# A change to a kernel

A Trainium2 kernel in raw Bass. Each change is traced through the code before it is run; then its result is given, and at the end why.

## The inputs

From the reference program:

~~~python
D_MODEL = 1024
BATCH = 1
SEQ = 2048
DEPTH = 1
C_CONV = 512
CONV_WIDTH = 31
N_HEADS = 8
HEAD_DIM = 64
H_IDX = 8
D_IDX = 64
TOPK_MAX = 256
Q_BLOCK = 128
D_FF = 2816
N_BRANCH = 2
RMS_EPS = 1e-6
LN_EPS = 1e-5
IN_SIZES = (2 * C_CONV, N_HEADS * HEAD_DIM, HEAD_DIM, HEAD_DIM, H_IDX * D_IDX, D_IDX, H_IDX, N_BRANCH * D_MODEL)
N_IN = 2 * C_CONV + N_HEADS * HEAD_DIM + 2 * HEAD_DIM + H_IDX * D_IDX + D_IDX + H_IDX + N_BRANCH * D_MODEL
kernel_name = "hybrid_conformer_conv_dsa_gated_block"
_drawn_inputs = setup_inputs
def setup_inputs(seed: int = 0) -> dict:
    key = jax.random.key(seed)
    ks = jax.random.split(key, 20)
    f32 = jnp.float32
    def nrm(k, shape, fan_in):
        return jax.random.normal(k, shape, f32) * (fan_in ** -0.5)
    def gain(k, shape):
        return 1.0 + 0.02 * jax.random.normal(k, shape, f32)
    return {
        "x": jax.random.normal(ks[0], (BATCH, SEQ, D_MODEL), f32),
        "norm_mix": gain(ks[1], (DEPTH, D_MODEL)),
        "w_in": nrm(ks[2], (DEPTH, D_MODEL, N_IN), D_MODEL),
        "b_gate": 0.02 * jax.random.normal(ks[3], (DEPTH, N_BRANCH * D_MODEL), f32),
        "conv_w": nrm(ks[4], (DEPTH, CONV_WIDTH, C_CONV), CONV_WIDTH),
        "conv_b": 0.02 * jax.random.normal(ks[5], (DEPTH, C_CONV), f32),
        "conv_ln_g": gain(ks[6], (DEPTH, C_CONV)),
        "conv_ln_b": 0.02 * jax.random.normal(ks[7], (DEPTH, C_CONV), f32),
        "w_conv_out": nrm(ks[8], (DEPTH, C_CONV, D_MODEL), C_CONV),
        "w_attn_out": nrm(ks[9], (DEPTH, N_HEADS * HEAD_DIM, D_MODEL), N_HEADS * HEAD_DIM),
        "w_out": nrm(ks[10], (DEPTH, D_MODEL, D_MODEL), D_MODEL),
        "norm_ffn": gain(ks[11], (DEPTH, D_MODEL)),
        "w_ffn_gate": nrm(ks[12], (DEPTH, D_MODEL, D_FF), D_MODEL),
        "w_ffn_up": nrm(ks[13], (DEPTH, D_MODEL, D_FF), D_MODEL),
        "w_ffn_down": nrm(ks[14], (DEPTH, D_FF, D_MODEL), D_FF),
        "norm_final": gain(ks[15], (D_MODEL,)),
    }
def setup_inputs(seed=0):
    import zlib
    import numpy as np
    out = dict(_drawn_inputs(seed))
    spreads = {}
    factors = {'b_gate': 8.0,
     'conv_b': 4.221,
     'conv_ln_g': 6.853,
     'conv_ln_b': 8.0,
     'norm_ffn': 4.074,
     'norm_final': 2.862}
    for name, (base, spread) in spreads.items():
        noise = np.random.default_rng([zlib.crc32(name.encode()), seed]).standard_normal(out[name].shape)
        drawn = base * np.exp(spread * noise) if base else spread * noise
        out[name] = __import__('jax').numpy.asarray(drawn.astype(out[name].dtype))
    for name, factor in factors.items():
        out[name] = (out[name] * factor).astype(out[name].dtype)
    return out
~~~

## The kernel

This version passes the check below. Parts that the changes do not touch are left out, as marked.

~~~python
import concourse.bass as bass
from concourse import mybir
from concourse.bass import ds
from contextlib import ExitStack
def build_block(nc, A):
    f32, f32r = mybir.dt.float32, mybir.dt.float32r
    ALU, ACT, AX = mybir.AluOpType, mybir.ActivationFunctionType, mybir.AxisListType
    P = 128
    SEQ, D = A["x"].shape[1], A["x"].shape[2]
    CC = A["conv_b"].shape[1]
    TAPS = A["conv_w"].shape[1]
    DFF = A["w_ffn_gate"].shape[2]
    HEADS, DH, TOPK = 8, 64, 256
    RMS_EPS, LN_EPS = 1e-6, 1e-5
    ROWS = 512
    GROUPS = SEQ // ROWS
    RT = ROWS // P
    KD = D // P
    KC = CC // P
    NF = DFF // P
    PARTS = [8, 8, 6]
    assert sum(PARTS) == NF
    ROUNDS = TOPK // 8
    MARK = -3.0e38
    MASKED = -3.0e37
    BIG = 1.0e30
    COL_A, COL_GT = 0, CC
    COL_Q = 2 * CC
    COL_KV = COL_Q + HEADS * DH
    COL_QI = COL_KV + 2 * DH
    COL_KIWI = COL_QI + HEADS * DH
    COL_GA = COL_KIWI + DH + HEADS
    COL_GB = COL_GA + D
    N_CONV, N_Q, N_GATE, N_CO = 2 * KC, 2 * HEADS * DH // P, KD, KC
    A_CONV, A_Q = 0, N_CONV
    A_KV = A_Q + N_Q
    A_KIWI = A_KV + 1
    A_GB = A_KIWI + 1
    A_GA = A_GB + N_GATE
    A_CO = A_GA + N_GATE
    LEN = {"A": A_CO + N_CO, "C": HEADS * DH // P + KD, "F": 3 * NF}
    ORDER = [("A", 0), ("C", 0)]
# ... lines 43 to 45 left out
    BASE, TOTAL = {}, 0
    for ph in ORDER:
        BASE[ph] = TOTAL
        TOTAL += LEN[ph[0]]
        assert LEN[ph[0]] % 2 == 0
    def blocks(g):
        return range(RT * g, RT * g + RT)
    def picks(b):
        return (b + 1) * P > TOPK
    def units(b):
        n = (b + 1) * P
        return [(s, min(512, n - s)) for s in range(0, n, 512)]
    IDX_UNITS = [sum(HEADS * len(units(b)) for b in blocks(g) if picks(b)) for g in range(GROUPS)]
    PICKED = [sum(picks(b) for b in blocks(g)) for g in range(GROUPS)]
# ... lines 60 to 68 left out
    gb_dram = nc.dram_tensor("gate_b_scratch", (GROUPS, P, KD, ROWS), f32, kind="Internal").ap()
    ma_dram = nc.dram_tensor("conv_branch_scratch", (GROUPS, P, KD, ROWS), f32, kind="Internal").ap()
    x1_dram = nc.dram_tensor("x1_scratch", (GROUPS, P, RT, D), f32, kind="Internal").ap()
    qs_dram = nc.dram_tensor("q_scratch", (GROUPS, P, HEADS, ROWS), f32, kind="Internal").ap()
    ctx = ExitStack()
    with ctx:
        def sb(name, shape, dt):
            return ctx.enter_context(nc.sbuf_tensor(name, shape, dt))
        def region(first, second):
            with nc.sbuf_tensor(*first) as a:
                pass
            return a, sb(*second)
        def sem(name):
            return ctx.enter_context(nc.semaphore(name))
        attn, HT = region(("attn", [P, 2 * KD * ROWS], f32), ("HT", [P, 2, KD, ROWS], f32r))
        GAIN = attn[:, 6 * ROWS:8 * ROWS]
        NY = attn[:, KD * ROWS:2 * KD * ROWS].rearrange("p (t d) -> p t d", t=RT)
        att = attn[:, 0:4 * ROWS].rearrange("p (j n) -> p j n", j=4)
        rsb = attn[:, 4 * ROWS:4 * ROWS + 2 * P].rearrange("p (s n) -> p s n", s=2)
        bcs = attn[:, 4 * ROWS + 2 * P:4 * ROWS + 4 * P].rearrange("p (s n) -> p s n", s=2)
        probs, HF = region(("probs", [P, 2, 2, SEQ], f32), ("HF", [P, 2, KD, ROWS], f32r))
        XR, QS = region(("XR", [P, RT, D], f32), ("QS", [P, HEADS, ROWS], f32r))
        YS, QI = region(("YS", [P, RT, D], f32), ("QI", [P, HEADS, ROWS], f32r))
        M = QI[:, :, :].rearrange("p (m a) n -> p m (a n)", m=2)
        ATS = QI[:, :, :].rearrange("p (m a) n -> p m a n", m=2)
        KH = sb("KH", [P, SEQ], f32r)
        KL = sb("KL", [P, SEQ], f32r)
        IH = sb("IH", [P, SEQ], f32r)
        IL = sb("IL", [P, SEQ], f32r)
        VV = sb("VV", [P, 2, SEQ // P, DH], f32r)
        WH = sb("WH", [P, 2, 1024], f32r)
        WL = sb("WL", [P, 2, 1024], f32r)
        RAW = sb("RAW", [P, 2, 1024], f32)
        TMP, PT = region(("TMP", [P, 4, 512], f32), ("PT", [P, 2, 2, 512], f32r))
        W = sb("W", [P, KC * (ROWS + TAPS - 1) + KC * ROWS + KD * ROWS], f32)
        XT = W[:, 0:RT * D].rearrange("p (t d) -> p t d", t=RT)
        XN = W[:, RT * D:(RT + 2) * D].rearrange("p (t d) -> p t d", t=2)
        W_USED = (RT + 2) * D
        GW = ROWS + TAPS - 1
        GLU = W[:, 0:KC * GW].rearrange("p (c n) -> p c n", c=KC)
        ACC = W[:, KC * GW:KC * GW + KC * ROWS].rearrange("p (c n) -> p c n", c=KC)
        SGA = W[:, KC * GW + KC * ROWS:].rearrange("p (c n) -> p c n", c=KD)
        SC = W[:, 0:RT * SEQ].rearrange("p (t n) -> p t n", t=RT)
        GB = W[:, 0:KD * ROWS].rearrange("p (c n) -> p c n", c=KD)
        MA = W[:, KD * ROWS:2 * KD * ROWS].rearrange("p (c n) -> p c n", c=KD)
        HIST = sb("HIST", [P, KC, TAPS - 1], f32)
        ident = sb("ident", [P, P], f32)
        identr = sb("identr", [P, P], f32r)
        meanm = sb("meanm", [P, P], f32)
        ones = sb("ones", [P, DH], f32)
        upper = sb("upper", [P, P], f32)
        dist = sb("dist", [P, 512], f32)
        vrow = W[0:44, W_USED + CC:W_USED + CC + P]
        vcol = sb("vcol", [P, 44], f32)
        cwrow = W[0:TAPS, W_USED:W_USED + CC]
        cw = sb("cw", [P, KC, 32], f32)
        wi = sb("wi", [P, RT, HEADS], f32)
        ssq = sb("ssq", [P, 4, 8], f32)
        m8 = sb("m8", [P, 8], f32)
        mx = sb("mx", [P, 2, 2], f32)
        den = sb("den", [P, 2, 2], f32)
        rs = sb("rs", [P, 2, 2], f32)
        PS = ctx.enter_context(nc.psum_tensor("PS", [P, 8, 512], f32))
        V_MIX, V_FFN, V_BG, V_CB, V_LG, V_LB = 0, 8, 16, 32, 36, 40
        w_in_slot = [sem("w_arrived0"), sem("w_arrived1")]
        w_hi, w_lo, w_used = sem("w_hi"), sem("w_lo"), sem("w_used")
        consts_in, consts_pool, vec_psum, vec_ready = sem("consts_in"), sem("consts_pool"), sem("vec_psum"), sem("vec_ready")
        identr_ready = sem("identr_ready")
        dstep, astep, gstep = sem("dve_step"), sem("act_step"), sem("pool_step")
        x_in, ssq_done, rstd_done, sqrt_done = sem("x_in"), sem("ssq_done"), sem("rstd_done"), sem("sqrt_done")
        xn_ready, xn_used, t_hi, t_ready = sem("xn_ready"), sem("xn_used"), sem("t_hi"), sem("t_ready")
        sig_done, glu_done, conv_step, conv_free = sem("sig_done"), sem("glu_done"), sem("conv_step"), sem("conv_free")
        q_hi, q_free = sem("q_hi"), sem("q_free")
        kv_copied, kv_psum, v_hi, v_ready = sem("kv_copied"), sem("kv_psum"), sem("v_hi"), sem("v_ready")
        acc_ready, mean_psum, sq_done, var_psum, ln_sqrt, ln_ready = (sem("acc_ready"), sem("mean_psum"), sem("sq_done"),
                                                                      sem("var_psum"), sem("ln_sqrt"), sem("ln_ready"))
        xc_ready, sw_done, sw_hi, sw_ready = sem("xc_ready"), sem("sw_done"), sem("sw_hi"), sem("sw_ready")
        gate_free, gb_stage, gb_out, ma_done, ma_out = sem("gate_free"), sem("gb_stage"), [sem("gb_out0"), sem("gb_out1")], sem("ma_done"), [sem("ma_out0"), sem("ma_out1")]
        qs_out, qs_in = sem("qs_out"), sem("qs_in")
        idx_psum, idx_relu, idx_sum = sem("idx_psum"), sem("idx_relu"), sem("idx_sum")
        tk_max, tk_rep = sem("topk_max"), sem("topk_replaced")
        m_ready, s_psum, max_done, exp_done = sem("mask_ready"), sem("s_psum"), sem("max_done"), sem("exp_done")
        pt_psum, pt_hi, pt_ready, pt_used = sem("pt_psum"), sem("pt_hi"), sem("pt_ready"), sem("pt_used")
        rsb_ready, pv_psum, bc_done, att_done = sem("rsb_ready"), sem("pv_psum"), sem("bc_copied"), sem("att_done")
        at_hi, at_ready = sem("at_hi"), sem("at_ready")
        gm_in, mg_sum, mg_hi, mg_ready = sem("gates_in"), sem("merged_sum"), sem("merged_hi"), sem("merged_ready")
        xr_in, wo_psum, x1_done, x1_out = sem("xr_in"), sem("wo_psum"), sem("x1_done"), sem("x1_out")
        x1_in, sg_done, up_done, h_prod, h_hi, h_ready = sem("x1_in"), sem("silu_done"), sem("up_copied"), sem("h_product"), sem("h_hi"), sem("h_ready")
        y_psum, y_copied, y_added, ny_done = sem("y_psum"), sem("y_copied"), sem("y_added"), sem("ny_done")
        gain_in, f_ssq, f_rstd, f_scaled, f_gained, y_out = sem("gain_in"), sem("f_ssq"), sem("f_rstd"), sem("f_scaled"), sem("f_gained"), sem("y_out")
        def s_bank(b, head):
            return 2 * (head % 2) if len(units(b)) <= 2 else 0
        def halves(b):
            mid = min(b + 1, 2 * ((b + 3) // 4))
            return [(0, mid), (mid, b + 1)]
        PT_END = []
        for b in range(SEQ // P):
            for j in range(HEADS // 2):
                PT_END.append((PT_END[-1] if PT_END else 0) + (b + 2) // 2)
        def att_j(j):
            return att[:, j, 0:ROWS]
        block = ctx.enter_context(nc.Block())
        @block.sync
        def _(sp):
            def load(c, slot, dst, src):
                if not isinstance(c, int) or c >= 2:
                    sp.wait_ge(w_lo, c - 1)
                sp.dma_start(dst, src).then_inc(w_in_slot[slot], 16)
            def cols(slot, k):
                return RAW[:, slot, :].rearrange("p (k n) -> p k n", k=k)
            def store_rows(g):
                for i, t in enumerate(range(RT - 1, -1, -1)):
                    sp.wait_ge(f_gained, RT * g + i + 1)
                    sp.dma_start(out_v[:, RT * g + t, :], NY[:, t, :]).then_inc(y_out, 16)
            for ph, g in ORDER:
                c0 = BASE[ph, g]
                if ph == "A":
# ... lines 186 to 188 left out
                    for col, at, n in ((COL_Q, A_Q, 4), (COL_QI, A_Q + 4, 4)):
                        with sp.Fori(0, n // 2) as i:
                            for u in range(2):
                                load(c0 + at + u + 2 * i, u, cols(u, KD), win_v[:, :, ds(col + P * u + 2 * P * i, P)])
# ... lines 193 to 232 left out
        def _(pool):
            steps = [0]
            def chained(ins):
                steps[0] += 1
                ins.then_inc(gstep, 1)
                pool.wait_ge(gstep, steps[0])
            def lo(c, slot):
                pool.wait_ge(w_hi, c + 1)
                nc.gpsimd.tensor_tensor(out=WL[:, slot, :], in0=RAW[:, slot, :], in1=WH[:, slot, :].bitcast(f32),
                                        op=ALU.subtract).then_inc(w_lo, 1)
            def lo_run(c0, n):
                with pool.Fori(0, n // 2) as i:
                    for u in range(2):
                        lo(c0 + u + 2 * i, u)
# ... lines 247 to 256 left out
            def hidden(n, base_h, up_to):
                pass
            h_done = 0
            y_done = 0
            for ph, g in ORDER:
# ... lines 262 to 265 left out
                for n in PARTS:
                    base_h = h_done
                    def product(j):
                        s = j % 2
                        pool.wait_ge(sg_done, base_h + j + 1)
                        pool.wait_ge(up_done, base_h + j + 1)
                        nc.gpsimd.tensor_tensor(out=TMP[:, s, :], in0=TMP[:, s, :], in1=TMP[:, 2 + s, :],
                                                op=ALU.mult).then_inc(h_prod, 1)
                    def h_lo(j):
                        pool.wait_ge(h_hi, base_h + j + 1)
                        nc.gpsimd.tensor_tensor(out=HT[:, 1, j, :], in0=TMP[:, j % 2, :], in1=HT[:, 0, j, :].bitcast(f32),
                                                op=ALU.subtract).then_inc(h_ready, 1)
                    def add_row(i):
                        t, half = RT - 1 - i // 2, i % 2
                        pool.wait_ge(y_copied, y_done // 2 + i // 2 + 1)
                        xr = XR[:, t, 512 * half:512 * half + 512]
                        nc.gpsimd.tensor_tensor(out=xr, in0=xr, in1=YS[:, t, 512 * half:512 * half + 512],
                                                op=ALU.add).then_inc(y_added, 1)
                    last_part = c0 + 3 * n == BASE[ph, g] + LEN["F"]
                    if c0 == BASE[ph, g]:
# ... lines 286 to 326 left out
        def _(act):
            def hi(c, slot):
                if isinstance(c, int) and c >= TOTAL:
                    return
                half = (c // 2 if isinstance(c, int) else None)
                act.wait_ge(w_in_slot[slot], hi_wait(c, slot))
                if not isinstance(c, int) or c >= 2:
                    act.wait_ge(w_used, c - 1)
                nc.scalar.activation(WH[:, slot, :], RAW[:, slot, :], ACT.Copy).then_inc(w_hi, 1)
            def hi_wait(c, slot):
                return (c - slot) * 8 + 16
            def used(c):
                act.wait_ge(w_used, c + 1)
# ... lines 340 to 346 left out
            N_CONSTS = 7
            n_step = [0]
            def row_ssq(t, src, dst, done):
                nc.scalar.activation(PS[:, 2 * t:2 * t + 2, :].rearrange("p a n -> p (a n)"), src, ACT.Square, accum_out=dst).then_inc(done, 1)
            idx_done, head_done, pt_done, pair_done, h_done, y_done = 0, 0, 0, 0, 0, 0
            norms, parts = 0, 0
# ... lines 353 to 365 left out
            def transposed_hi(dst, vec, n):
                act.wait_ge(xn_used, RT * (n + 1))
                if n == 0:
                    act.wait_ge(vec_ready, 1)
                for k in range(KD):
                    nc.scalar.activation(dst[:, 0, k, :], PS[:, k, :], ACT.Copy,
                                         scale=vcol[:, vec + k:vec + k + 1]).then_inc(t_hi, 1)
            for ph, g in ORDER:
                c0 = BASE[ph, g]
                if ph == "A":
# ... lines 376 to 412 left out
                    for j, (dst, c) in enumerate(((KH, c0 + A_KV), (IH, c0 + A_KIWI))):
# ... lines 414 to 417 left out
                        nc.scalar.activation(TMP[:, 2 + j, :], PS[:, 4 + j, :], ACT.Copy,
                                             scale=1.0 if j == 0 else HEADS ** -0.5).then_inc(kv_copied, 1)
                        hi(c + 2, c % 2)
                    for d in range(KD):
# ... lines 422 to 471 left out
                    for b in blocks(g):
                        if not picks(b):
                            continue
                        for h in range(HEADS):
                            for s, w in units(b):
                                act.wait_ge(idx_psum, idx_done + 1)
                                if idx_done >= 4:
                                    act.wait_ge(idx_sum, idx_done - 3)
                                nc.scalar.activation(TMP[:, idx_done % 4, 0:w], PS[:, idx_done % 8, 0:w], ACT.Relu,
                                                     scale=DH ** -0.5).then_inc(idx_relu, 1)
                                idx_done += 1
                elif ph == "C":
                    def evacuate(lo_t, hi_t):
                        nonlocal pt_done
                        for t2 in range(lo_t, hi_t, 2):
                            w = min(2, hi_t - t2) * 2 * P
                            s = pt_done % 2
                            act.wait_ge(pt_psum, pt_done + 1)
                            if pt_done >= 2:
                                act.wait_ge(pt_used, pt_done - 1)
                            nc.scalar.activation(PT[:, s, 0, 0:w], PS[:, 4 + s, 0:w], ACT.Copy).then_inc(pt_hi, 1)
                            pt_done += 1
                    def weigh(n):
                        s = n % 2
                        act.wait_ge(pv_psum, n + 1)
                        if n >= 2:
                            act.wait_ge(att_done, 2 * (n - 1))
                        nc.scalar.activation(bcs[:, s, :], PS[:, 6 + s, 2 * P:3 * P], ACT.Copy).then_inc(bc_done, 1)
                    pairs = [(b, j) for b in blocks(g) for j in range(HEADS // 2)]
                    for i, (b, j) in enumerate(pairs):
                        for e in range(2):
                            h = 2 * j + e
                            n = (b + 1) * P
                            act.wait_ge(max_done, head_done + 1)
                            if e == 0 and pair_done >= 2:
                                act.wait_ge(pt_psum, PT_END[pair_done - 2])
                                act.wait_ge(rsb_ready, 2 * (pair_done - 1))
                            nb = (len(units(b)))
                            bank0 = s_bank(b, head_done)
                            pr = pair_done % 2
                            nc.scalar.activation(probs[:, pr, e, 0:n],
                                                 PS[:, bank0:bank0 + nb, :].rearrange("p a n -> p (a n)")[:, 0:n], ACT.Exp,
                                                 bias=mx[:, pr, e:e + 1], scale=2.0 ** -(h + 1),
                                                 accum_out=den[:, pr, e:e + 1]).then_inc(exp_done, 1)
                            head_done += 1
                            if i > 0:
# ... lines 518 to 524 left out
                    for j in range(HEADS // 2):
                        if j == 0:
                            act.wait_ge(att_done, 2 * pair_done)
                        nc.scalar.activation(ATS[:, 0, j, :], att_j(j), ACT.Copy).then_inc(at_hi, 1)
                    act.wait_ge(m_ready, RT * (g + 1))
# ... lines 530 to 550 left out
                else:
# ... lines 552 to 556 left out
                    if g < GROUPS - 1:
                        act.wait_ge(idx_sum, sum(IDX_UNITS[:g + 2]))
                    for n in PARTS:
                        base_h = h_done
                        def h_hi_part(j):
                            act.wait_ge(h_prod, base_h + j + 1)
                            nc.scalar.activation(HT[:, 0, j, :], TMP[:, j % 2, :], ACT.Copy).then_inc(h_hi, 1)
# ... lines 564 to 583 left out
                        if last_part:
                            hi(c0 + n + 1, 1)
                        if not last_part:
                            if y_done:
                                act.wait_ge(y_added, 2 * y_done)
                            for i, t in enumerate(range(RT - 1, -1, -1)):
                                if i < RT - 1:
                                    act.wait_ge(y_psum, (RT - 1) * parts + i + 1)
                                else:
                                    used(c0 + n - 1)
                                    hi(c0 + n + 1, 1)
                                nc.scalar.activation(YS[:, t, :], PS[:, 2 * t:2 * t + 2, :].rearrange("p a n -> p (a n)"),
                                                     ACT.Copy).then_inc(y_copied, 1)
                                y_done += 1
                        parts += 1
                        c0 += n
                    for i, t in enumerate(range(RT - 1, -1, -1)):
                        act.wait_ge(ny_done, RT * g + i + 1)
                        if i == RT - 1 and g < GROUPS - 1:
                            act.dma_start(QS[:, :, :].bitcast(f32), qs_dram[g + 1]).then_inc(qs_in, 16)
                        if i:
                            act.wait_ge(f_ssq, RT * g + i)
                        nc.scalar.activation(TMP[:, 0:2, :].rearrange("p a n -> p (a n)"), NY[:, t, :], ACT.Square,
                                             accum_out=ssq[:, 3, t:t + 1]).then_inc(f_ssq, 1)
                    act.wait_ge(f_ssq, RT * (g + 1))
        @block.vector
        def _(dve):
            steps = [0]
            def chained(ins):
                steps[0] += 1
                ins.then_inc(dstep, 1)
                dve.wait_ge(dstep, steps[0])
            norms = 0
            idx_done, picked, head_done, pt_done, pair_done, conv_n, masks = 0, 0, 0, 0, 0, 0, 0
            def rstd_rows():
                nonlocal norms
                dve.wait_ge(ssq_done, RT * (norms + 1))
                ms, y, t = ssq[:, 1, 0:4], ssq[:, 2, 0:4], ssq[:, 3, 4:8]
                if norms == 0 or True:
                    nc.vector.tensor_scalar(ms, ssq[:, 0, 0:4], 1.0 / D, RMS_EPS, ALU.mult, ALU.add).then_inc(sqrt_done, 1)
                dve.wait_ge(sqrt_done, 2 * norms + 2)
                newton(ms, y, t2rows, rstd_done)
                norms += 1
            t2rows = m8[:, 0:4]
            def newton(ms, y, t, done):
                chained(nc.vector.reciprocal(y, y))
                chained(nc.vector.tensor_tensor(out=t, in0=y, in1=y, op=ALU.mult))
                chained(nc.vector.tensor_tensor(out=t, in0=t, in1=ms, op=ALU.mult))
                chained(nc.vector.tensor_scalar(t, t, -0.5, 1.5, ALU.mult, ALU.add))
                nc.vector.tensor_tensor(out=y, in0=y, in1=t, op=ALU.mult).then_inc(done, 1)
            def transposed_lo(dst, vec, n):
                for k in range(KD):
                    dve.wait_ge(t_hi, n * KD + k + 1)
                    nc.vector.scalar_tensor_tensor(out=dst[:, 1, k, :], in0=PS[:, k, :], scalar=vcol[:, vec + k:vec + k + 1],
                                                   in1=dst[:, 0, k, :].bitcast(f32), op0=ALU.mult,
                                                   op1=ALU.subtract).then_inc(t_ready, 1)
            def tap(k):
                nonlocal conv_n
                for c in range(KC):
                    if conv_n >= 1:
                        pass
                    dve.wait_ge(conv_step, KC * conv_n - KC + c + 1)
                    nc.vector.scalar_tensor_tensor(out=ACC[:, c, :], in0=GLU[:, c, k:k + ROWS], scalar=cw[:, c, k:k + 1],
                                                   in1=ACC[:, c, :], op0=ALU.mult, op1=ALU.add).then_inc(conv_step, 1)
                conv_n += 1
            def taps(k0, k1):
                nonlocal conv_n
                with dve.Fori(0, k1 - k0) as i:
                    for c in range(KC):
                        dve.wait_ge(conv_step, KC * conv_n - KC + c + 1 + KC * i)
                        nc.vector.scalar_tensor_tensor(out=ACC[:, c, :], in0=GLU[:, c, ds(k0 + i, ROWS)],
                                                       scalar=cw[:, c, ds(k0 + i, 1)], in1=ACC[:, c, :], op0=ALU.mult,
                                                       op1=ALU.add).then_inc(conv_step, 1)
                conv_n += k1 - k0
            nc.vector.memset(HIST[:, :, :], 0.0).then_inc(q_free, 4)
            dve.wait_ge(q_free, 4)
            dve.wait_ge(consts_pool, 1)
            nc.vector.tensor_copy(identr[:, :], ident[:, :]).then_inc(identr_ready, 1)
            for ph, g in ORDER:
                c0 = BASE[ph, g]
                if ph == "A":
# ... lines 665 to 677 left out
                    for c in range(KC):
                        nc.vector.tensor_scalar(ACC[:, c, :], GLU[:, c, 0:ROWS], cw[:, c, 0:1],
                                                vcol[:, V_CB + c:V_CB + c + 1], ALU.mult, ALU.add).then_inc(conv_step, 1)
                    conv_n += 1
                    for j in range(N_Q):
# ... lines 683 to 707 left out
                    taps(TAPS - 8, TAPS)
                    dve.wait_ge(conv_step, KC * conv_n)
                    nc.vector.memset(m8[:, :], 0.0).then_inc(acc_ready, 1)
                    dve.wait_ge(mean_psum, g + 1)
                    for c in range(KC):
                        nc.vector.tensor_tensor(out=ACC[:, c, :], in0=ACC[:, c, :], in1=PS[:, 6, :],
                                                op=ALU.subtract).then_inc(xc_ready, 1)
                    dve.wait_ge(var_psum, g + 1)
                    nc.vector.tensor_scalar(TMP[:, 0, :], PS[:, 7, :], LN_EPS, None, ALU.add).then_inc(ln_sqrt, 1)
                    dve.wait_ge(ln_sqrt, 2 * g + 2)
                    ms, y, t = TMP[:, 0, :], TMP[:, 1, :], TMP[:, 2, :]
                    chained(nc.vector.reciprocal(y, y))
                    chained(nc.vector.tensor_tensor(out=t, in0=y, in1=y, op=ALU.mult))
                    chained(nc.vector.tensor_tensor(out=t, in0=t, in1=ms, op=ALU.mult))
                    chained(nc.vector.tensor_scalar(t, t, -0.5, 1.5, ALU.mult, ALU.add))
                    chained(nc.vector.tensor_tensor(out=y, in0=y, in1=t, op=ALU.mult))
                    for c in range(KC):
                        nc.vector.tensor_tensor(out=ACC[:, c, :], in0=ACC[:, c, :], in1=y, op=ALU.mult).then_inc(ln_ready, 1)
                    for c in range(KC):
                        dve.wait_ge(sw_hi, KC * g + c + 1)
                        nc.vector.tensor_tensor(out=HT[:, 1, c, :], in0=ACC[:, c, :], in1=HT[:, 0, c, :].bitcast(f32),
                                                op=ALU.subtract).then_inc(sw_ready, 1)
                    for d in range(KD):
                        dve.wait_ge(w_used, c0 + A_CO + d // 2 + 1)
                        if d == 0:
                            dve.wait_ge(gate_free, KD * (g + 1))
                        nc.vector.tensor_tensor(out=SGA[:, d, :], in0=PS[:, d % 4, :], in1=SGA[:, d, :],
                                                op=ALU.mult).then_inc(ma_done, 1)
                    for s in range(2):
                        dve.wait_ge(ma_out[s], 16 * (g + 1) * KD // 2)
                    for t, b in enumerate(blocks(g)):
                        n = (b + 1) * P
                        if not picks(b):
                            chained(nc.vector.memset(SC[:, t, 0:n], MARK))
                            chained(nc.vector.tensor_tensor(out=SC[:, t, n - P:n], in0=SC[:, t, n - P:n], in1=upper[:, :],
                                                            op=ALU.add))
                            continue
                        nu = len(units(b))
                        for h in range(HEADS):
                            for u, (s, w) in enumerate(units(b)):
                                dve.wait_ge(idx_relu, idx_done + 1)
                                src = TMP[:, idx_done % 4, 0:w]
                                if h == 0:
                                    nc.vector.tensor_scalar(SC[:, t, s:s + w], src, wi[:, t, h:h + 1], None,
                                                            ALU.mult).then_inc(idx_sum, 1)
                                else:
                                    dve.wait_ge(idx_sum, idx_done - nu + 1)
                                    nc.vector.scalar_tensor_tensor(out=SC[:, t, s:s + w], in0=src, scalar=wi[:, t, h:h + 1],
                                                                   in1=SC[:, t, s:s + w], op0=ALU.mult,
                                                                   op1=ALU.add).then_inc(idx_sum, 1)
                                idx_done += 1
                        dve.wait_ge(idx_sum, idx_done)
                        chained(nc.vector.tensor_tensor(out=SC[:, t, n - P:n], in0=SC[:, t, n - P:n], in1=upper[:, :], op=ALU.add))
                    for t, b in enumerate(blocks(g)):
                        if not picks(b):
                            continue
                        n = (b + 1) * P
                        for i in range(picked * ROUNDS + 1, (picked + 1) * ROUNDS + 1):
                            nc.vector.max(m8[:, :], SC[:, t, 0:n]).then_inc(tk_max, 1)
                            dve.wait_ge(tk_max, i)
                            nc.vector.match_replace(SC[:, t, 0:n], m8[:, :], SC[:, t, 0:n], MARK).then_inc(tk_rep, 1)
                            dve.wait_ge(tk_rep, i)
                        picked += 1
                elif ph == "C":
                    def build_mask(t, b):
                        nonlocal masks
                        n = (b + 1) * P
                        chained(nc.vector.tensor_scalar(SC[:, t, 0:n], SC[:, t, 0:n], MARK, -BIG, ALU.not_equal, ALU.mult))
                        if t >= 2:
                            dve.wait_ge(s_psum, HEADS * (masks - 1))
                        for s, w in units(b):
                            ins = nc.vector.scalar_tensor_tensor(out=M[:, t % 2, s:s + w], in0=SC[:, t, s:s + w],
                                                                 scalar=float(s - b * P), in1=dist[:, 0:w], op0=ALU.add, op1=ALU.add)
                        ins.then_inc(m_ready, 1)
                        masks += 1
                    def evacuate(lo_t, hi_t):
                        nonlocal pt_done
                        for t2 in range(lo_t, hi_t, 2):
                            w = min(2, hi_t - t2) * 2 * P
                            s = pt_done % 2
                            dve.wait_ge(pt_hi, pt_done + 1)
                            nc.vector.tensor_tensor(out=PT[:, s, 1, 0:w], in0=PS[:, 4 + s, 0:w], in1=PT[:, s, 0, 0:w].bitcast(f32),
                                                    op=ALU.subtract).then_inc(pt_ready, 1)
                            pt_done += 1
                    def weigh(n, b, j):
                        s = n % 2
                        dve.wait_ge(bc_done, n + 1)
                        t = b % RT
                        for e in range(2):
                            nc.vector.tensor_tensor(out=att[DH * e:DH * e + DH, j, t * P:(t + 1) * P],
                                                    in0=PS[0:DH, 6 + s, e * P:(e + 1) * P], in1=bcs[DH * e:DH * e + DH, s, :],
                                                    op=ALU.mult).then_inc(att_done, 1)
                    pairs = [(b, j) for b in blocks(g) for j in range(HEADS // 2)]
                    for t in range(2):
                        build_mask(t, RT * g + t)
                    for i, (b, j) in enumerate(pairs):
                        pr = pair_done % 2
                        if j == 0 and b % RT >= 1 and b % RT + 1 < RT:
                            build_mask(b % RT + 1, b + 1)
                        for e in range(2):
                            h = 2 * j + e
                            n = (b + 1) * P
                            dve.wait_ge(s_psum, head_done + 1)
                            nb = len(units(b))
                            bank0 = s_bank(b, head_done)
                            chained(nc.vector.tensor_reduce(mx[:, pr, e:e + 1],
                                                            PS[:, bank0:bank0 + nb, :].rearrange("p a n -> p (a n)")[:, 0:n],
                                                            op=ALU.max, axis=AX.X))
                            nc.vector.tensor_scalar(mx[:, pr, e:e + 1], mx[:, pr, e:e + 1], -2.0 ** -(h + 1), None,
                                                    ALU.mult).then_inc(max_done, 1)
                            head_done += 1
                            if i > 0:
                                evacuate(*halves(pairs[i - 1][0])[e])
                        if i > 0:
                            weigh(pair_done - 1, *pairs[i - 1])
                        dve.wait_ge(exp_done, 2 * pair_done + 2)
                        chained(nc.vector.reciprocal(rs[:, pr, :], den[:, pr, :]))
                        if pair_done >= 2:
                            dve.wait_ge(pv_psum, pair_done - 1)
                        for e in range(2):
                            nc.vector.tensor_scalar(rsb[:, pr, DH * e:DH * e + DH], ones[:, :], rs[:, pr, e:e + 1], None,
# ... lines 829 to 838 left out
                    for d in range(KD):
                        dve.wait_ge(w_used, c0 + d // 2 + 1)
                        chained(nc.vector.tensor_tensor(out=GB[:, d, :], in0=PS[:, d % 4, :], in1=GB[:, d, :], op=ALU.mult))
                        nc.vector.tensor_tensor(out=GB[:, d, :], in0=GB[:, d, :], in1=MA[:, d, :], op=ALU.add).then_inc(mg_sum, 1)
                        if d >= 1:
                            dve.wait_ge(mg_hi, KD * g + d)
# ... lines 845 to 851 left out
                    for t in range(RT):
                        nc.vector.tensor_tensor(out=XR[:, t, :], in0=PS[:, 2 * t:2 * t + 2, :].rearrange("p a n -> p (a n)"),
                                                in1=XR[:, t, :], op=ALU.add).then_inc(x1_done, 1)
                    rstd_rows()
                    transposed_lo(HF, V_FFN, 2 * g + 1)
                else:
                    dve.wait_ge(y_added, 2 * RT * (len(PARTS) - 1) * (g + 1))
                    for i, t in enumerate(range(RT - 1, -1, -1)):
# ... lines 860 to 863 left out
                        nc.vector.tensor_tensor(out=NY[:, t, :], in0=PS[:, 2 * t:2 * t + 2, :].rearrange("p a n -> p (a n)"),
                                                in1=XR[:, t, :], op=ALU.add).then_inc(ny_done, 1)
        @block.tensor
        def _(pe):
            mm = nc.tensor.matmul
            def rows_t(n):
                for t in range(RT):
                    pe.wait_ge(xn_ready, RT * n + t + 1)
                    for k in range(KD):
                        ins = nc.tensor.transpose(PS[:, k, t * P:(t + 1) * P], XN[:, t % 2, k * P:(k + 1) * P], ident[:, :])
                    ins.then_inc(xn_used, 1)
            def col_chunk(c, slot, bank, src, ready=None, ready_at=0):
                pe.wait_ge(w_lo, c + 1)
                for k in range(KD):
                    if ready is not None:
                        pe.wait_ge(ready, ready_at + k + 1)
                    wh, wl = WH[:, slot, k * P:(k + 1) * P], WL[:, slot, k * P:(k + 1) * P]
                    mm(PS[:, bank, :], wh, src[:, 0, k, :], start=k == 0, stop=False)
                    mm(PS[:, bank, :], wh, src[:, 1, k, :], start=False, stop=False)
                    ins = mm(PS[:, bank, :], wl, src[:, 0, k, :], start=False, stop=k == KD - 1)
                ins.then_inc(w_used, 1)
            def half_chunk(c, slot, banks, src, ready=None, ready_at=0):
                pe.wait_ge(w_lo, c + 1)
                for e in range(2):
                    for k in range(KC):
                        if ready is not None:
                            pe.wait_ge(ready, ready_at + k + 1)
                        at = slice(k * 2 * P + e * P, k * 2 * P + (e + 1) * P)
                        o = PS[:, banks[e], :]
                        mm(o, WH[:, slot, at], src(0, k), start=k == 0, stop=False)
                        mm(o, WH[:, slot, at], src(1, k), start=False, stop=False)
                        ins = mm(o, WL[:, slot, at], src(0, k), start=False, stop=k == KC - 1)
                ins.then_inc(w_used, 1)
            def row_chunk(c, slot, src, k, first, last, order, row_done=None, before=None):
                pe.wait_ge(w_lo, c + 1)
                for t in order:
                    if before is not None and t in before:
                        pe.wait_ge(*before[t])
                    for part in range(2):
                        lhs = src[:, part, k, t * P:(t + 1) * P]
# ... lines 904 to 918 left out
            for ph, g in ORDER:
                c0 = BASE[ph, g]
                if ph == "A":
# ... lines 922 to 969 left out
                    for t, b in enumerate(blocks(g)):
                        if not picks(b):
                            continue
                        for h in range(HEADS):
                            for s, w in units(b):
                                if idx_done >= 8:
                                    pe.wait_ge(idx_relu, idx_done - 7)
                                o, lhs = PS[:, idx_done % 8, 0:w], QI[:, h, t * P:(t + 1) * P]
                                mm(o, lhs, IH[:, s:s + w], start=True, stop=False)
                                mm(o, lhs, IL[:, s:s + w], start=False, stop=True).then_inc(idx_psum, 1)
                                idx_done += 1
                elif ph == "C":
# ... lines 982 to 988 left out
                    def transposed_pv(n, b, lo_t, hi_t):
# ... lines 990 to 993 left out
                        def values(i, at):
                            t2 = tiles[i]
                            s = at % 2
                            pe.wait_ge(pt_ready, at + 1)
                            for k in range(t2, min(t2 + 2, b + 1)):
                                o = PS[:, 6 + pr, 0:2 * P]
                                vh, vl = VV[:, 0, k, :], VV[:, 1, k, :]
                                ph_, pl_ = PT[:, s, 0, (k - t2) * 2 * P:(k - t2 + 1) * 2 * P], PT[:, s, 1, (k - t2) * 2 * P:(k - t2 + 1) * 2 * P]
                                mm(o[0:DH, :], vh, ph_, start=k == 0, stop=False)
                                mm(o[0:DH, :], vh, pl_, start=False, stop=False)
                                ins = mm(o[0:DH, :], vl, ph_, start=False, stop=k == b)
                            ins.then_inc(pt_used, 1)
                        base = pt_done
                        for i, t2 in enumerate(tiles):
                            s = pt_done % 2
                            if pt_done >= 2:
                                pe.wait_ge(pt_ready, pt_done - 1)
                            for k in range(t2, min(t2 + 2, b + 1)):
                                for e in range(2):
# ... lines 1013 to 1020 left out
                    def finish(n):
                        pr = n % 2
                        pe.wait_ge(rsb_ready, 2 * n + 2)
                        mm(PS[:, 6 + pr, 2 * P:3 * P], rsb[:, pr, :], ident[:, :], start=True, stop=True).then_inc(pv_psum, 1)
                    pairs = [(b, j) for b in blocks(g) for j in range(HEADS // 2)]
                    last = None
                    for i, (b, j) in enumerate(pairs):
                        t = b % RT
                        for e in range(2):
# ... lines 1030 to 1033 left out
                            if head_done >= back:
                                pe.wait_ge(exp_done, head_done - back + 1)
                            bank0 = s_bank(b, head_done)
                            for u, (s, w) in enumerate(units(b)):
# ... lines 1038 to 1070 left out
                else:
                    if g < GROUPS - 1:
                        pe.wait_ge(idx_relu, sum(IDX_UNITS[:g + 2]))
                    pe.wait_ge(t_ready, KD * (2 * g + 2))
                    for p, n in enumerate(PARTS):
# ... lines 1076 to 1094 left out
_INS = ["x", "norm_mix", "w_in", "b_gate", "conv_w", "conv_b", "conv_ln_g", "conv_ln_b", "w_conv_out", "w_attn_out",
        "w_out", "norm_ffn", "w_ffn_gate", "w_ffn_up", "w_ffn_down", "norm_final"]
def kernel(**inputs):
# ... lines 1098 to 1102 left out
    for name in _INS:
        a = np.ascontiguousarray(inputs[name])
        arrays[f"in_{name}"] = a
        aps[name] = nc.dram_tensor(f"in_{name}", a.shape, mybir.dt.from_np(a.dtype), kind="ExternalInput").ap()
    aps["out"] = nc.dram_tensor("out_0", arrays["in_x"].shape, mybir.dt.float32, kind="ExternalOutput").ap()
# ... lines 1108 to 1111 left out
~~~

## The check

Each version is built for the chip and then run in the instruction-level simulator with its race detector on. The run must end, and the outputs must be finite and agree with the reference within bounds. A version can fail by a data race, a semaphore race, a deadlock, NaN or inf, wrong values, a read of memory that it has not written, or a refusal by the build. The simulator fills memory that was never written with NaN and refuses most reads of bytes that still belong to an earlier tile. The race detector takes semaphore waits and drains, with what follows from them, as order. Queue order serves between TensorE's matmuls and transposes, except in the row-tile case below; on another engine it does not order a compute instruction's write after an earlier compute instruction's read, whatever the distance. It also counts as data races, when nothing orders them, two engines on one PSUM bank and 32-partition quadrant, reads included; two matmuls from different row tiles of one tiling mode into one bank and quadrant; and two Pool instructions in which different Q7 cores both read or both write the same 16 partitions, the cores being counted from each operand's start partition. A wait on an engine's compute instruction covers its earlier compute instructions. Most reads of SBUF or PSUM bytes last written under another tensor's name are refused, padding included.

## Change 1, to the kernel above

~~~diff
--- before.py
+++ after.py
@@ -4,6 +4,7 @@
 from contextlib import ExitStack
 def build_block(nc, A):
     f32, f32r = mybir.dt.float32, mybir.dt.float32r
+    i32 = mybir.dt.int32
     ALU, ACT, AX = mybir.AluOpType, mybir.ActivationFunctionType, mybir.AxisListType
     P = 128
     SEQ, D = A["x"].shape[1], A["x"].shape[2]
@@ -125,6 +126,11 @@
         wi = sb("wi", [P, RT, HEADS], f32)
         ssq = sb("ssq", [P, 4, 8], f32)
         m8 = sb("m8", [P, 8], f32)
+        flags, ties = region(("flags", [P, 1024], mybir.dt.uint8), ("ties", [P, 512], mybir.dt.float16))
+        key, bit = sb("key", [P, RT], i32), sb("bit", [P, RT], i32)
+        cand, flip = sb("cand", [P, RT], i32), sb("flip", [P, RT], i32)
+        cnt, count, room = sb("cnt", [P, RT, 2], f32), sb("count", [P, RT], f32), sb("room", [P, RT], f32)
+        carry = sb("carry", [P, 1], f32)
         mx = sb("mx", [P, 2, 2], f32)
         den = sb("den", [P, 2, 2], f32)
         rs = sb("rs", [P, 2, 2], f32)
@@ -146,7 +152,7 @@
         gate_free, gb_stage, gb_out, ma_done, ma_out = sem("gate_free"), sem("gb_stage"), [sem("gb_out0"), sem("gb_out1")], sem("ma_done"), [sem("ma_out0"), sem("ma_out1")]
         qs_out, qs_in = sem("qs_out"), sem("qs_in")
         idx_psum, idx_relu, idx_sum = sem("idx_psum"), sem("idx_relu"), sem("idx_sum")
-        tk_max, tk_rep = sem("topk_max"), sem("topk_replaced")
+        bit_step = sem("bit_step")
         m_ready, s_psum, max_done, exp_done = sem("mask_ready"), sem("s_psum"), sem("max_done"), sem("exp_done")
         pt_psum, pt_hi, pt_ready, pt_used = sem("pt_psum"), sem("pt_hi"), sem("pt_ready"), sem("pt_used")
         rsb_ready, pv_psum, bc_done, att_done = sem("rsb_ready"), sem("pv_psum"), sem("bc_copied"), sem("att_done")
@@ -614,7 +620,8 @@
                 ins.then_inc(dstep, 1)
                 dve.wait_ge(dstep, steps[0])
             norms = 0
-            idx_done, picked, head_done, pt_done, pair_done, conv_n, masks = 0, 0, 0, 0, 0, 0, 0
+            turns = [0]
+            idx_done, head_done, pt_done, pair_done, conv_n, masks = 0, 0, 0, 0, 0, 0
             def rstd_rows():
                 nonlocal norms
                 dve.wait_ge(ssq_done, RT * (norms + 1))
@@ -738,9 +745,8 @@
                     for t, b in enumerate(blocks(g)):
                         n = (b + 1) * P
                         if not picks(b):
-                            chained(nc.vector.memset(SC[:, t, 0:n], MARK))
-                            chained(nc.vector.tensor_tensor(out=SC[:, t, n - P:n], in0=SC[:, t, n - P:n], in1=upper[:, :],
-                                                            op=ALU.add))
+                            chained(nc.vector.memset(SC[:, t, 0:n], 0.0))
+                            chained(nc.vector.tensor_scalar(SC[:, t, n - P:n], upper[:, :], 0.0, None, ALU.is_lt))
                             continue
                         nu = len(units(b))
                         for h in range(HEADS):
@@ -758,26 +764,62 @@
                                 idx_done += 1
                         dve.wait_ge(idx_sum, idx_done)
                         chained(nc.vector.tensor_tensor(out=SC[:, t, n - P:n], in0=SC[:, t, n - P:n], in1=upper[:, :], op=ALU.add))
-                    for t, b in enumerate(blocks(g)):
-                        if not picks(b):
-                            continue
-                        n = (b + 1) * P
-                        for i in range(picked * ROUNDS + 1, (picked + 1) * ROUNDS + 1):
-                            nc.vector.max(m8[:, :], SC[:, t, 0:n]).then_inc(tk_max, 1)
-                            dve.wait_ge(tk_max, i)
-                            nc.vector.match_replace(SC[:, t, 0:n], m8[:, :], SC[:, t, 0:n], MARK).then_inc(tk_rep, 1)
-                            dve.wait_ge(tk_rep, i)
-                        picked += 1
+                    chosen = [(t, b) for t, b in enumerate(blocks(g)) if picks(b)]
+                    TURNS = sum(-(-(b + 1) * P // 1024) for t, b in chosen) + 6
+                    def count_rows(op, step):
+                        for t, b in chosen:
+                            n = (b + 1) * P
+                            for u, s in enumerate(range(0, n, 1024)):
+                                w = min(1024, n - s)
+                                step(nc.vector.tensor_scalar(flags[:, 0:w], SC[:, t, s:s + w], cand[:, t:t + 1].bitcast(f32), 0.0,
+                                                             op, ALU.add, accum_out=cnt[:, t, u:u + 1]))
+                        step(nc.vector.tensor_tensor(out=count[:, :], in0=cnt[:, :, 0], in1=cnt[:, :, 1], op=ALU.add))
+                    chained(nc.vector.memset(cnt[:, :, :], 0.0))
+                    chained(nc.vector.memset(key[:, :], 0))
+                    chained(nc.vector.memset(cand[:, :], 0))
+                    chained(nc.vector.memset(bit[:, :], 1 << 30))
+                    count_rows(ALU.is_ge, chained)
+                    chained(nc.vector.tensor_scalar(flip[:, :], count[:, :], float(TOPK), -1.0, ALU.is_lt, ALU.mult))
+                    chained(nc.vector.tensor_tensor(out=cand[:, :], in0=bit[:, :], in1=flip[:, :], op=ALU.bitwise_xor))
+                    with dve.Fori(0, 31) as i:
+                        def turn(ins):
+                            ins.then_inc(bit_step, 1)
+                            turns[0] += 1
+                            dve.wait_ge(bit_step, turns[0] + TURNS * i)
+                        before = turns[0]
+                        count_rows(ALU.is_ge, turn)
+                        turn(nc.vector.scalar_tensor_tensor(out=cand[:, :], in0=count[:, :], scalar=float(TOPK), in1=bit[:, :],
+                                                            op0=ALU.is_ge, op1=ALU.mult))
+                        turn(nc.vector.tensor_tensor(out=key[:, :], in0=key[:, :], in1=cand[:, :], op=ALU.bitwise_or))
+                        turn(nc.vector.tensor_scalar(bit[:, :], bit[:, :], 1, None, ALU.logical_shift_right))
+                        turn(nc.vector.tensor_tensor(out=cand[:, :], in0=key[:, :], in1=bit[:, :], op=ALU.bitwise_or))
+                        turn(nc.vector.tensor_tensor(out=cand[:, :], in0=cand[:, :], in1=flip[:, :], op=ALU.bitwise_xor))
+                        assert turns[0] - before == TURNS
+                    turns[0] += 30 * TURNS
+                    count_rows(ALU.is_gt, chained)
+                    chained(nc.vector.tensor_scalar(room[:, :], count[:, :], -1.0, float(TOPK), ALU.mult, ALU.add))
+                    for t, b in chosen:
+                        for s, w in units(b):
+                            sc, tie, kth = SC[:, t, s:s + w], ties[:, 0:w], cand[:, t:t + 1].bitcast(f32)
+                            chained(nc.vector.tensor_scalar(tie, sc, kth, None, ALU.is_equal))
+                            chained(nc.vector.tensor_tensor_scan(tie, tie, tie, carry[:, 0:1] if s else 0.0, ALU.add, ALU.bypass))
+                            chained(nc.vector.tensor_copy(carry[:, 0:1], tie[:, w - 1:w]))
+                            chained(nc.vector.tensor_scalar(tie, tie, room[:, t:t + 1], None, ALU.is_gt))
+                            chained(nc.vector.scalar_tensor_tensor(out=tie, in0=sc, scalar=kth, in1=tie, op0=ALU.is_le, op1=ALU.mult))
+                            chained(nc.vector.scalar_tensor_tensor(out=sc, in0=sc, scalar=kth, in1=tie, op0=ALU.is_lt, op1=ALU.max))
                 elif ph == "C":
                     def build_mask(t, b):
                         nonlocal masks
                         n = (b + 1) * P
-                        chained(nc.vector.tensor_scalar(SC[:, t, 0:n], SC[:, t, 0:n], MARK, -BIG, ALU.not_equal, ALU.mult))
+                        for s, w in units(b):
+                            ins = nc.vector.tensor_scalar(SC[:, t, s:s + w], SC[:, t, s:s + w], -BIG, float(s - b * P),
+                                                          ALU.mult, ALU.add)
+                        chained(ins)
                         if t >= 2:
                             dve.wait_ge(s_psum, HEADS * (masks - 1))
                         for s, w in units(b):
-                            ins = nc.vector.scalar_tensor_tensor(out=M[:, t % 2, s:s + w], in0=SC[:, t, s:s + w],
-                                                                 scalar=float(s - b * P), in1=dist[:, 0:w], op0=ALU.add, op1=ALU.add)
+                            ins = nc.vector.tensor_tensor(out=M[:, t % 2, s:s + w], in0=SC[:, t, s:s + w], in1=dist[:, 0:w],
+                                                          op=ALU.add)
                         ins.then_inc(m_ready, 1)
                         masks += 1
                     def evacuate(lo_t, hi_t):
~~~

### Trace

1. The diff, in order.
 - An alias `i32`.
 - New SBUF tensors: `flags` (uint8, 1024) and `ties` (fp16, 512) over one region, int32 `key/bit/cand/flip`, and fp32 `cnt/count/room/carry`.
 - `tk_max` and `tk_rep` are replaced by `bit_step`.
 - `picked` goes and `turns` comes.
 - Unpicked blocks hold 0/1 instead of MARK in `SC`.
 - The max/match_replace rounds become a bitwise threshold search, a tie scan and a 0/1 result in `SC`.
 - `build_mask` scales and shifts `SC` per unit, then adds `dist` into `M`.

2. Space. Per partition:
 - HT, HF, XR, YS: 32768 + 32768 + 16384 + 16384 = 98304.
 - KH, KL, IH, IL: 32768. VV: 8192. WH, WL, RAW: 24576. TMP: 8192. W: 8312·4 = 33248. Running total 205280.
 - HIST 480, ident/identr/meanm 1536, ones 256, upper 512, dist 2048, vcol 176, cw 512, wi 128, ssq 128, m8 32, mx/den/rs 48: total 211136.
 - The change adds 1024 + 64 + 32 + 16 + 16 + 4 = 1156, giving 212292.

 The Trainium skill's SBUF page leaves 224 − 16, about 208 KiB. Rounding each tensor up to 32 bytes gives 211200 + 1280 = 212480, and rounding to 64 gives 212896. The printed allocations fit, narrowly.

3. Names. `flags` and `ties` cover the same 1024 bytes. `flags` is only written. `ties` is first written by `tensor_scalar(tie, sc, kth, None, ALU.is_equal)` over 0:w, then read over 0:w, so no read crosses names. `cand[...].bitcast(f32)` stays in its own tensor. `cnt`, `key`, `cand` and `bit` are memset before use. `flip` is written before the first xor, `count` before `flip`, and `room` before the scan. `carry` is read only for s > 0, after unit 0 copied into it.

4. Are the removed semaphores awaited elsewhere? The printed users were only the removed DVE rounds. DVE reached `build_mask` in program order, and other engines see `m_ready` and `idx_sum`, both kept.

5. Loop counts. Group 0 chooses b=2,3 (n=384, 512), one slice each, so TURNS = 2+6 = 8. The body issues 2 counts, 1 add, then multiply, or, shift, or, xor: 8. Trip 0 waits 1..8, trip 15 waits 121..128, trip 30 waits 241..248. `turns` becomes 8 + 30·8 = 248.
 Group 1: b=4..7, n=640..1024, one slice each, TURNS 10, first wait 249, last 558. Groups 2 and 3: two slices each, TURNS 14, ending at 992 and 1426. Every wait equals the increments issued so far and each follows its own instruction, so neither a hang nor an ambiguous wait appears. `chained` is not used inside the loop, so `dstep` stays a static count.

6. Ordering between neighbours. DVE writes `flags` repeatedly, and `cnt` and `cand` are read and rewritten; each instruction is waited on before the next, including the step from the last `turn` to `count_rows(ALU.is_gt, chained)`. Same-engine read-after-write needs that wait by the skill's VectorE page, and it is present. The two-input instructions all start at partition 0, so different quadrants do not arise.

7. Does the search find the 256th value? `cand`=0 first, so `count` is the number of scores ≥ 0. With at least 256, `flip` is −0.0 converted to 0; otherwise −1, all ones. Next `cand = bit ^ flip`: 0x40000000 (2.0) or 0xBFFFFFFF (just above −2.0).
 Each trip keeps `bit` in `key` when count ≥ 256, shifts, and forms `(key|bit)^flip`. For negatives the complement makes a larger key a larger float, so the greedy choice is right. Bits 30..0 take 31 trips. At the last, bit 1 becomes 0 and `cand = key ^ flip`, the threshold. `(count>=256)*bit` is in fp32, but a power of two up to 2^30 is exact. The skill states that bitwise and logical shifts are exact on the 32-bit lane.

8. Can a NaN candidate be compared? Positive branch: exponent 0xFF needs scores near 2^127. Negative branch: if bit 30 is refused, the next is 0xDFFFFFFF, about −3.7e19. Any row of a chosen block has at least 257 unmasked scores above that, so bit 29 is kept and the exponent is never all ones. In group 0 the unpicked columns t=0,1 have cnt 0 and `cand` drifts to 0xFFFFFFFF, but only chosen columns are read as float; the other reads are integer bitwise. No NaN enters arithmetic.

9. Slices. At b=8, n=1152, slices 1024 and 128 fill `cnt` u=0,1. At b=15, n=2048, two of 1024. At n ≤ 1024, u=1 keeps the memset zero. `accum_out` with op1 add sums fp32 flags. The uint8 output holds 0/1 in SBUF, where the PSUM write rule does not apply.

10. Ties. `room` = 256 − count(> kth), at least 1. The scan is an inclusive running count of ties; fp16 holds integers exactly up to 2048, the largest possible. `carry` passes it on: at b=15, s=512, 1024, 1536 start from the last element of the unit before. An excess tie gives 1 through `is_le`·tie; a smaller score gives 1 through `is_lt`; greater scores and the first `room` ties give 0. Exactly 256 zeros remain, earliest ties first. Masked scores near −3e37 give 1.
 Could a builder check on low-precision accumulation refuse the fp16 scan? The Trainium skill does not say. The counter output `cnt` is fp32, and the values are exact; this remains a small risk.

11. Unpicked blocks. 0:n is zeroed, then the diagonal block becomes `upper < 0`. The old code used `upper` as an additive mask, negative in the future. b=0 covers 0:128 and b=1 covers 0:256, all allowed except the diagonal's future. This matches the old not_equal flags.

12. `build_mask`. At b=15 four units write SC·(−1e30) + (s − 1920). Only the last carries `dstep`, but a wait on an engine's compute instruction covers its earlier compute instructions, so the four reads into `M` are ordered. The value is (flag·−BIG + offset) + dist, the old association. The `s_psum` wait for t ≥ 2 still precedes the write of `M[:, t % 2]`, and `m_ready` rides on its last write.

13. Weighing. No certain fault appears. The riskiest new access is the comparison against `cand` inside the `Fori`, closed by `dve.wait_ge(bit_step, turns[0] + TURNS * i)` with the exact 8/10/14 accounting. The remaining doubts are the tight SBUF total, a few hundred bytes free, and builder acceptance of mixed dtypes and the fp16 scan. The forecast is a pass.

Verdict before the run: it passes the check (chance of passing: 79 in 100).

### Result

The version passed the check.

## Why change 1 passed

A near version failed with a data race:

~~~text
RaceCondition: Single-core race (core 0)
WRITE(flags) without proper synchronization with prior op WRITE(flags) which is DVE instruction #222, but this WRITE is only synchronized with DVE instructions through #221.
Prior Instruction I-8631 : DVE TensorScalarPtr wait:S[dve_step]>=20 out=[dt.uint8@flags_set:[[1024, 128], [1, 384]], dt.float32@cnt_set+4:[[8, 128], [1, 1]]] in=[dt.float32@W_set+4096:[[8312, 128], [1, 384]], dt.float32@cand_set+2:[[4, 128], [1, 1]], 0] op0=AluOpType.is_ge reverse0=False op1=AluOpType.add reverse1=False apply_transpose=False is_tensor_scalar_addr=False is_scalar_tensor_tensor=False is_tensor_tensor_scan=False negate_second_output=False 
[cut]
~~~

From that version to this one (the hunks that bear on the fault; one other is left out):

~~~diff
--- before.py
+++ after.py
@@ -766,18 +766,18 @@
                         chained(nc.vector.tensor_tensor(out=SC[:, t, n - P:n], in0=SC[:, t, n - P:n], in1=upper[:, :], op=ALU.add))
                     chosen = [(t, b) for t, b in enumerate(blocks(g)) if picks(b)]
-                    def count_rows(op):
+                    TURNS = sum(-(-(b + 1) * P // 1024) for t, b in chosen) + 6
+                    def count_rows(op, step):
                         for t, b in chosen:
                             n = (b + 1) * P
                             for u, s in enumerate(range(0, n, 1024)):
                                 w = min(1024, n - s)
-                                ins = nc.vector.tensor_scalar(flags[:, 0:w], SC[:, t, s:s + w], cand[:, t:t + 1].bitcast(f32), 0.0,
-                                                              op, ALU.add, accum_out=cnt[:, t, u:u + 1])
-                        return ins
+                                step(nc.vector.tensor_scalar(flags[:, 0:w], SC[:, t, s:s + w], cand[:, t:t + 1].bitcast(f32), 0.0,
+                                                             op, ALU.add, accum_out=cnt[:, t, u:u + 1]))
+                        step(nc.vector.tensor_tensor(out=count[:, :], in0=cnt[:, :, 0], in1=cnt[:, :, 1], op=ALU.add))
                     chained(nc.vector.memset(cnt[:, :, :], 0.0))
                     chained(nc.vector.memset(key[:, :], 0))
                     chained(nc.vector.memset(cand[:, :], 0))
                     chained(nc.vector.memset(bit[:, :], 1 << 30))
-                    chained(count_rows(ALU.is_ge))
-                    chained(nc.vector.tensor_tensor(out=count[:, :], in0=cnt[:, :, 0], in1=cnt[:, :, 1], op=ALU.add))
+                    count_rows(ALU.is_ge, chained)
                     chained(nc.vector.tensor_scalar(flip[:, :], count[:, :], float(TOPK), -1.0, ALU.is_lt, ALU.mult))
                     chained(nc.vector.tensor_tensor(out=cand[:, :], in0=bit[:, :], in1=flip[:, :], op=ALU.bitwise_xor))
@@ -788,6 +788,5 @@
                             dve.wait_ge(bit_step, turns[0] + TURNS * i)
                         before = turns[0]
-                        turn(count_rows(ALU.is_ge))
-                        turn(nc.vector.tensor_tensor(out=count[:, :], in0=cnt[:, :, 0], in1=cnt[:, :, 1], op=ALU.add))
+                        count_rows(ALU.is_ge, turn)
                         turn(nc.vector.scalar_tensor_tensor(out=cand[:, :], in0=count[:, :], scalar=float(TOPK), in1=bit[:, :],
                                                             op0=ALU.is_ge, op1=ALU.mult))
@@ -798,6 +797,5 @@
                         assert turns[0] - before == TURNS
                     turns[0] += 30 * TURNS
-                    chained(count_rows(ALU.is_gt))
-                    chained(nc.vector.tensor_tensor(out=count[:, :], in0=cnt[:, :, 0], in1=cnt[:, :, 1], op=ALU.add))
+                    count_rows(ALU.is_gt, chained)
                     chained(nc.vector.tensor_scalar(room[:, :], count[:, :], -1.0, float(TOPK), ALU.mult, ALU.add))
                     for t, b in chosen:
~~~

The easiest place to break was the shared scratch output `flags[:, 0:w]`. Every slice of every chosen block writes it from column 0, though nothing reads it. The near version issued all slices from `count_rows(op)` and waited only on the last, as in `chained(count_rows(ALU.is_ge))`. Its message names a TensorScalarPtr writing 384 bytes of `flags`, reading `W_set+4096` and `cand_set+2`, which is block t=2 of group 0, and a later WRITE(flags) synchronized only through #221, not #222. The later instruction is cut off; it is likely the t=3 slice. The rule comes from the message: queue order on DVE did not order the two writes.

The passing version hands each slice to `step`, so `chained` or `turn` adds an increment and a wait before the next slice. All three uses are covered: before, inside and after the `Fori`.

The extra waits need matching counts. `TURNS = sum(-(-(b + 1) * P // 1024) for t, b in chosen) + 6` gives 8, 10, 14 and 14 for the four groups. `turn` runs once for each slice and six more times, so thresholds reach 248, 558, 992 and 1426, and the `assert` holds.

Whether two such writes would go wrong on a chip was not run.

The trace in hindsight. The forecast was right. Step 6 decided it: it names the repeated writes of `flags` and the wait after each instruction. It cites only the read-after-write rule, while the near version's fault was write after write. Step 5's counts recompute correctly. One number in step 2 is false: "rounding to 64 gives 212896". Under that rounding `W` becomes 33280 and the total is 212928. The pass settles the doubts about space, mixed dtypes and the fp16 scan, for the build and the simulator. Step 13 ranked the `cand` comparison as riskiest; the near run broke on `flags`.

To carry over. When a loop of DVE instructions reuses one throwaway output tile, check for a wait between each pair of writes, even if only the accumulator output is read. Then recount the loop's semaphore stride for the added increments.
